# A change to a kernel

A Trainium2 kernel in Tile for eight cores. Each change is traced through the code before it is run; then its result is given, and at the end why.

## The inputs

From the reference program:

~~~python
D_MODEL = 1024
BATCH = 1
SEQ = 256
DEPTH = 1
CHUNK = 64
Q_BLOCK = 128
A_HEADS = 8
A_HEAD_DIM = 64
A_WIDTH = A_HEADS * A_HEAD_DIM
IDX_HEADS = 8
IDX_DIM = 64
IDX_TOPK_MAX = 256
B_HEADS = 4
B_QK_DIM = 64
B_V_DIM = 128
B_QK_WIDTH = B_HEADS * B_QK_DIM
B_WIDTH = B_HEADS * B_V_DIM
MIX_WIDTH = A_WIDTH + B_WIDTH
IN_WIDTH = 3 * A_WIDTH + IDX_HEADS * IDX_DIM + IDX_DIM + IDX_HEADS + 2 * B_QK_WIDTH + 2 * B_WIDTH
REL_BUCKETS = 32
REL_MAX_DIST = 128
N_EXPERTS = 32
TOP_K = 4
D_FF = 1024
SWIGLU_LIMIT = 7.0
SWIGLU_ALPHA = 1.702
ROPE_BASE = 10000.0
RMS_EPS = 1e-5
LN_EPS = 1e-6
kernel_name = "hybrid_dsa_retention_moe_block"
_drawn_inputs = setup_float32
def setup_float32(seed: int = 0) -> dict:
    key = jax.random.key(0)
    ks = jax.random.split(key, 16)
    f32 = jnp.float32
    def nrm(k, shape, scale):
        return jax.random.normal(k, shape, f32) * scale
    return {
        "x": nrm(ks[0], (BATCH, SEQ, D_MODEL), 1.0),
        "norm1_gain": 1.0 + nrm(ks[1], (DEPTH, D_MODEL), 0.02),
        "w_in": nrm(ks[2], (DEPTH, D_MODEL, IN_WIDTH), D_MODEL ** -0.5),
        "rel_bias": nrm(ks[3], (REL_BUCKETS, A_HEADS), 0.5),
        "idx_k_ln_gain": 1.0 + nrm(ks[4], (DEPTH, IDX_DIM), 0.02),
        "idx_k_ln_bias": nrm(ks[5], (DEPTH, IDX_DIM), 0.02),
        "ret_gn_gain": 1.0 + nrm(ks[6], (DEPTH, B_WIDTH), 0.02),
        "w_out": nrm(ks[7], (DEPTH, MIX_WIDTH, D_MODEL), MIX_WIDTH ** -0.5),
        "norm2_gain": 1.0 + nrm(ks[8], (DEPTH, D_MODEL), 0.02),
        "w_router": nrm(ks[9], (DEPTH, D_MODEL, N_EXPERTS), D_MODEL ** -0.5),
        "b_router": nrm(ks[10], (DEPTH, N_EXPERTS), 0.01),
        "w_mlp1": nrm(ks[11], (DEPTH, N_EXPERTS, D_MODEL, 2 * D_FF), D_MODEL ** -0.5),
        "b_mlp1": nrm(ks[12], (DEPTH, N_EXPERTS, 2 * D_FF), 0.01),
        "w_mlp2": nrm(ks[13], (DEPTH, N_EXPERTS, D_FF, D_MODEL), D_FF ** -0.5),
        "b_mlp2": nrm(ks[14], (DEPTH, N_EXPERTS, D_MODEL), 0.01),
        "final_gain": 1.0 + nrm(ks[15], (D_MODEL,), 0.02),
    }
def setup_float32(seed=0):
    import zlib
    import numpy as np
    out = dict(_drawn_inputs(seed))
    spreads = {}
    factors = {'b_mlp1': 8.0, 'b_mlp2': 8.0, 'final_gain': 2.863}
    for name, (base, spread) in spreads.items():
        noise = np.random.default_rng([zlib.crc32(name.encode()), seed]).standard_normal(out[name].shape)
        drawn = base * np.exp(spread * noise) if base else spread * noise
        out[name] = jnp.asarray(drawn.astype(out[name].dtype))
    for name, factor in factors.items():
        out[name] = (out[name] * factor).astype(out[name].dtype)
    return out
def setup_inputs():
    return {k: jnp.asarray(v).astype(jnp.bfloat16) for k, v in setup_float32(0).items()}
~~~

## The kernel

This version passes the check below. Parts that the changes do not touch are left out, as marked.

~~~python
from contextlib import ExitStack
import numpy as np
from concourse import mybir
import concourse.bass as bass
F16 = mybir.dt.float16
F32 = mybir.dt.float32
I32 = mybir.dt.int32
BF = mybir.dt.bfloat16
AF = mybir.ActivationFunctionType
OP = mybir.AluOpType
AX = mybir.AxisListType
CORES = ("core_a", "core_b", "hbm")
WINDOW = 1280
CAP = 64
GROUPS = [list(range(8))]
SYNC = mybir.DependencyInfo(mybir.DependencyClass.Sync, mybir.DependencyReason.DATA)
def input_shard_spec():
    return {
        "rel_bias": (None, CORES),
        "ret_gn_gain": (None, CORES),
        "w_out": (None, None, CORES),
        "w_router": (None, CORES, None),
        "w_mlp1": (None, CORES, None, None),
        "b_mlp1": (None, CORES, None),
        "w_mlp2": (None, CORES, None, None),
        "b_mlp2": (None, CORES, None),
    }
def _bucket(rel):
    n = abs(rel)
    b = 16 if rel > 0 else 0
    if n < 8:
        return b + n
    for i, lim in enumerate((12, 16, 23, 32, 46, 64, 91)):
        if n < lim:
            return b + 8 + i
    return b + 15
def _tables():
    inv = (1.0 / (np.float32(10000.0) ** np.linspace(0.0, 1.0, 32, dtype=np.float32))).astype(np.float32)
    ang = np.arange(256, dtype=np.float32)[:, None] * inv[None, :]
# ... lines 40 to 59 left out
def kernel(tc, ins, outs):
    nc = tc.nc
    V, S, G, PE = nc.vector, nc.scalar, nc.gpsimd, nc.tensor
# ... lines 63 to 69 left out
    x = ins["x"][0]
    def ev(i, out, in_, scale=None):
        if i % 2 == 0:
            if scale is None:
                V.tensor_copy(out, in_)
            else:
                V.tensor_scalar(out, in_, scale, None, OP.mult)
        else:
            if scale is None:
                S.activation(out, in_, AF.Copy)
            else:
                S.activation(out, in_, AF.Copy, scale=scale)
    with (
        tc.tile_pool(name="big", bufs=1) as big,
        tc.tile_pool(name="keep", bufs=1) as keep,
        tc.tile_pool(name="dr", bufs=1, space=bass.MemoryType.DRAM) as dr,
        ExitStack() as early_pools,
    ):
        ch = early_pools.enter_context(tc.tile_pool(name="ch", bufs=1))
        R0, R3 = 0, 32768 * 3 + 32768
        off = [R3]
        def early(shape, dt, name):
            n = int(np.prod(shape[1:])) * mybir.dt.size(dt)
            t = big.tile(shape, dt, name=name, offset=off[0])
            off[0] += (n + 31) // 32 * 32
            assert off[0] <= R3 + 32768, name
            return t
# ... lines 97 to 108 left out
        def load(dst, src, size):
            i = nc.sync.dma_start(out=dst, in_=src)
            stream.append((i, size))
            tot = size
            for j in range(len(stream) - 2, -1, -1):
                tot += stream[j][1]
                if tot > WINDOW:
                    tc.add_manual_dep(i.ins, stream[j][0].ins.name, SYNC, reason="stream window")
                    break
# ... lines 118 to 120 left out
        hot = ch.tile([32, 384], F16, name="hot")
        G.dma_start(out=hot[:], in_=hot_d[:, :])
        rb = ch.tile([32, 1], BF, name="rb")
        G.dma_start(out=rb[:], in_=ins["rel_bias"][:, :])
        prm = ch.tile([10, 128], BF, name="prm")
        S.dma_start(out=prm[0:8, :], in_=ins["norm1_gain"][0].rearrange("(k p) -> k p", p=128))
        S.dma_start(out=prm[8:9, :], in_=bass.AP(ins["idx_k_ln_gain"][:].tensor, 0, [[64, 1], [0, 2], [1, 64]]))
        S.dma_start(out=prm[9:10, :], in_=bass.AP(ins["idx_k_ln_bias"][:].tensor, 0, [[64, 1], [0, 2], [1, 64]]))
        load(widx[:], w_in[:, :, bass.ds(1536 + pid * 64, 64)], 240)
        load(wkw[:], w_in[:, :, 2048:2120], 260)
        for (m, j, base, st) in ((0, 0, 0, None), (1, 0, 512, None), (0, 1, 2120, 2), (1, 1, 2376, 2)):
            o = base + (pid * 64 if st is None else (pid // 2) * 64)
            load(wqk[:, :, m, j, :], w_in[:, :, bass.ds(o, 64)], 240)
        for j, o in enumerate((1024 + pid * 64, 2632 + pid * 64, 2632 + (pid // 2) * 128 + 64 - (pid % 2) * 64, 3144 + pid * 64)):
            load(wv[:, :, j, :], w_in[:, :, bass.ds(o, 64)], 240)
        cst = keep.tile([128, 576], F16, name="cst")
        ident, flip, tri, blk, iota = (cst[:, 0:128], cst[:, 128:256], cst[:, 256:384], cst[:, 384:512], cst[:, 512:576])
        one = keep.tile([128, 128], F16, name="one")
        G.memset(one[:], 1.0)
        G.affine_select(ident, one[:], [[1, 128]], OP.is_equal, 0.0, base=0, channel_multiplier=-1)
        G.affine_select(flip, one[:], [[1, 128]], OP.is_equal, 0.0, base=-127, channel_multiplier=1)
        G.affine_select(tri, one[:], [[1, 128]], OP.is_ge, 0.0, base=0, channel_multiplier=-1)
        G.affine_select(blk.rearrange("p (a b) -> p a b", b=4), one[:].rearrange("p (a b) -> p a b", b=4), [[4, 32], [0, 4]], OP.is_ge, 0.0, base=3, channel_multiplier=-1)
        G.affine_select(blk.rearrange("p (a b) -> p a b", b=4), blk.rearrange("p (a b) -> p a b", b=4), [[-4, 32], [0, 4]], OP.is_ge, 0.0, base=0, channel_multiplier=1)
        G.iota(iota, [[1, 64]], base=1, channel_multiplier=0, allow_small_or_imprecise_dtypes=True)
        rope = ch.tile([128, 576], F16, name="rope")
        G.dma_start(out=rope[64:128, :], in_=rope_d[:, :])
        gng = ch.tile([128, 64], BF, name="gng")
        G.dma_start(out=gng[:], in_=ins["ret_gn_gain"][0].partition_broadcast(128))
        dec = ch.tile([128, 256], F16, name="dec")
        G.dma_start(out=dec[:], in_=dec_d[bass.ds(pid // 2, 1)].rearrange("o p n -> p (o n)"))
        wo = ch.tile([128, 8, 128], BF, name="wo")
        load(wo[:], ins["w_out"][0].rearrange("(p b) d -> p b d", b=8), 256)
        xs = ch.tile([128, 2, 128], BF, name="xs")
        G.tensor_copy(xs[:], xt[:, :, bass.ds(pid * 128, 128)])
        wr = ch.tile([128, 32], BF, name="wr")
        G.dma_start(out=wr[:], in_=ins["w_router"][0])
        br = keep.tile([128, 32], BF, name="br")
        G.dma_start(out=br[:], in_=ins["b_router"][0].partition_broadcast(128))
        b1 = keep.tile([4, 2048], BF, name="b1")
        G.dma_start(out=b1[:], in_=ins["b_mlp1"][0])
        prm2 = ch.tile([9, 128], BF, name="prm2")
        G.dma_start(out=prm2[0:8, :], in_=ins["norm2_gain"][0].rearrange("(k p) -> k p", p=128))
        G.dma_start(out=prm2[8:9, :], in_=ins["norm2_gain"][0].rearrange("(k p) -> k p", p=128)[bass.ds(pid, 1), :])
        b2 = keep.tile([4, 1024], BF, name="b2")
        G.dma_start(out=b2[:], in_=ins["b_mlp2"][0])
        sel = keep.tile([4, 256], F16, name="sel")
        G.dma_start(out=sel[:], in_=sel_d[:, :])
        PIECES = ((0, 512), (512, 256), (768, 256))
        selq = keep.tile([4, 128], F16, name="selq")
        G.affine_select(selq[:].rearrange("p (a b) -> p a b", b=4), one[0:4].rearrange("p (a b) -> p a b", b=4), [[0, 32], [1, 4]], OP.is_equal, 0.0, base=0, channel_multiplier=-1)
        fgq = keep.tile([4, 256], BF, name="fgq")
        gf = keep.tile([128, 256], F32, name="gf")
        fgt = ins["final_gain"][:].tensor
        for (c0, w) in PIECES:
            G.dma_start(out=fgq[:, c0 // 4:(c0 + w) // 4], in_=bass.AP(fgt, c0, [[w // 4, 4], [1, w // 4]]))
        w1, w2 = {}, {}
        for e, o in ((0, 0), (1, 32768), (2, 98304)):
            t = big.tile([128, 8, 2048], BF, name=f"w1_{e}", offset=o)
            w1[e] = [t[:, :, 512 * n:512 * n + 512] for n in range(4)]
        for e, o in ((0, 65536), (1, 65536 + 16384), (2, 0), (3, 16384)):
            w2[e] = None
        def wsrc(name, e):
            return ins[name][0, e].rearrange("(k p) f -> p k f", p=128)
        def load_rows(dst, src, width, per):
            for k in range(0, 8, per):
                load(dst[:, k:k + per, :], src[:, k:k + per, :], per * width // 4)
        def load_halves(dst, src):
            for n in range(4):
                load_rows(dst[n], src[:, :, 512 * n:512 * n + 512], 512, 2)
        load_halves(w1[0], wsrc("w_mlp1", 0))
        load_halves(w1[1], wsrc("w_mlp1", 1))
        for e, o in ((0, 65536), (1, 65536 + 16384)):
            w2[e] = big.tile([128, 8, 1024], BF, name=f"w2_{e}", offset=o)
            load_rows(w2[e], wsrc("w_mlp2", e), 1024, 1)
        pkf = keep.tile([128, 2, 81], F32, name="pk")
        pkall = keep.tile([128, 8, 162], F32, name="pkall")
        pk = pkf[:].bitcast(F16)
        with (
            tc.tile_pool(name="ps", bufs=8, space=bass.MemoryType.PSUM) as ps,
            tc.collective(replica_groups=GROUPS, shared_outs=[qiT[:], mixall[:], pkall[:]], sems=3) as cc,
        ):
            sem_q, sem_m, sem_p = cc.sems
            def bank(shape, dt, name):
                return ps.tile(shape, dt, name=name, tag="b")
            identb = ch.tile([128, 128], BF, name="identb")
            V.tensor_copy(identb[:], ident)
            ep = ch.tile([128, 3], F32, name="ep")
# ... lines 209 to 211 left out
            prmf = ch.tile([128, 10], F32, name="prmf")
            gn1f, lngf = prmf[:, 0:8], prmf[:, 8:10]
            prmf2 = keep.tile([128, 9], F32, name="prmf2")
            gn2f, gn2of = prmf2[:, 0:8], prmf2[:, 8:9]
            def warm(n, pool, **kw):
                pw = pool.tile([128, 512], F32, name="pw", **kw)
                for i in range(n):
                    PE.matmul(pw[:], ident, cst[:, 0:512], start=True, stop=True)
            pu = bank([1, 384], F32, "pu")
            rbh = ch.tile([32, 1], F16, name="rbh")
            V.tensor_copy(rbh[:], rb[:])
            PE.matmul(pu[:], rbh[:], hot[:], start=True, stop=True)
            us = ch.tile([1, 384], F16, name="us")
            V.tensor_copy(us[:], pu[:])
            ud = dr.tile([1, 384], F16, name="ud")
            G.dma_start(out=ud[:], in_=us[:])
            tf = ch.tile([128, 256], F16, name="tf")
            uda = ud[:]
            G.dma_start(out=tf[:], in_=bass.AP(uda.tensor, uda.offset, [[1, 128], [1, 256]]))
            ss = ch.tile([128, 2], F32, name="ss")
            rs = ch.tile([128, 2], F32, name="rs")
# ... lines 233 to 250 left out
            qim = ch.tile([64, 192], F16, name="qim")
            kin = ch.tile([128, 2, 64], F16, name="kin")
            kiT = ch.tile([64, 256], F16, name="kiT")
            wi = ch.tile([128, 2, 8], F16, name="wi")
            kst = ch.tile([128, 2, 6], F32, name="kst")
            kmv = ch.tile([128, 2, 2], F32, name="kmv")
            krs = ch.tile([128, 2], F32, name="krs")
# ... lines 258 to 261 left out
            inc = cc.remote_dma_broadcast_einops(qiT[:], qim[:], remote_sem=sem_q, repeat="R p f -> S p R f")
            cc.wait_inc(sem_q, inc, acquire=[qiT[:]])
            pki = bank([128, 2, 72], F32, "pki")
            for t in range(2):
# ... lines 266 to 275 left out
            dwA = ch.tile([128, 8, 128], F16, name="dwA")
            dwB = ch.tile([128, 8, 64], F16, name="dwB")
# ... lines 278 to 283 left out
            qkT = ch.tile([128, 2, 256], F16, name="qkT")
# ... lines 285 to 289 left out
            t1 = ch.tile([128, 512], F16, name="t1")
            G.tensor_tensor(t1[64:128, :].rearrange("p (a b) -> p a b", a=2), qkT[64:128], rope[64:128, 0:256].unsqueeze(1).to_broadcast([64, 2, 256]), OP.mult)
            rA = big.tile([128, 8, 256], F16, name="rA", offset=oht)
            rB = ch.tile([128, 8, 128], F16, name="rB")
# ... lines 294 to 318 left out
            WA = ch.tile([128, 256], F32, name="WA")
            WB = ch.tile([128, 128], F32, name="WB")
# ... lines 321 to 326 left out
            rq = ch.tile([128, 2, 256], F16, name="rq")
            t2 = ch.tile([128, 512], F16, name="t2")
            V.tensor_tensor(t2[64:128, :].rearrange("p (a b) -> p a b", a=2), prt[64:128, :].rearrange("p (a b) -> p a b", a=2), rope[64:128, 256:512].unsqueeze(1).to_broadcast([64, 2, 256]), OP.mult)
            G.tensor_tensor(rq[64:128].rearrange("p a b -> p (a b)"), t1[64:128, :], t2[64:128, :], OP.add)
            vt = ch.tile([128, 2, 192], F16, name="vt")
            gg = ch.tile([128, 2, 64], F32, name="gg")
            sg = ch.tile([128, 2, 64], F32, name="sg")
# ... lines 334 to 346 left out
            m8 = ch.tile([128, 16, 8], F32, name="m8")
            lg = ch.tile([128, 384], F32, name="lg")
            ex = ch.tile([128, 384], F16, name="ex")
            mx = ch.tile([128, 2], F32, name="mx")
            sm = ch.tile([128, 2], F32, name="sm")
            pl = bank([128, 384], F32, "pl")
            def probs(t, W, a, b):
                V.tensor_scalar(lg[:, a:b], W[:], -1e35, 1e30, OP.is_lt, OP.mult)
                V.scalar_tensor_tensor(lg[:, a:b], lg[:, a:b], -1e30, pl[:, a:b], OP.add, OP.add)
                V.tensor_reduce(mx[:, t:t + 1], lg[:, a:b], AX.X, OP.max, negate=True)
                S.activation(ex[:, a:b], lg[:, a:b], AF.Exp, bias=mx[:, t:t + 1], accum_out=sm[:, t:t + 1])
# ... lines 358 to 363 left out
            sT = ch.tile([128, 384], F16, name="sT")
# ... lines 365 to 373 left out
            yst = ch.tile([128, 2, 6], F32, name="yst")
            ymv = ch.tile([128, 2, 2], F32, name="ymv")
            yrs = ch.tile([128, 2], F32, name="yrs")
            yn = ch.tile([128, 2, 64], F32, name="yn")
# ... lines 378 to 386 left out
            mt = ch.tile([128, 2, 128], F16, name="mt")
# ... lines 388 to 392 left out
            eT = ch.tile([128, 3, 128], F16, name="eT")
# ... lines 394 to 400 left out
            wrg = ch.tile([128, 32], F16, name="wrg")
# ... lines 402 to 418 left out
            mine = ch.tile([128, 256], F16, name="mine")
            V.tensor_copy(mine[:], pm[:])
            inc = 0
            for h in range(2):
                inc += cc.remote_dma_broadcast_einops(mixall[64 * h:64 * h + 64], mine[64 * h:64 * h + 64], remote_sem=sem_m, repeat="R (a b) f -> S (R a) b f", sizes={"b": 8})
            cc.wait_inc(sem_m, inc, acquire=[mixall[:]])
            warm(10, ps, tag="b")
            px = bank([128, 2, 128], F32, "px")
# ... lines 427 to 434 left out
            x1T = ch.tile([128, 256], F16, name="x1T")
# ... lines 436 to 440 left out
            sq = ch.tile([128, 128], F32, name="sq")
# ... lines 442 to 444 left out
            inc = cc.remote_dma_broadcast_einops(pkall[:], pkf[:].rearrange("p t c -> p (t c)"), remote_sem=sem_p, repeat="R p f -> S p R f")
            cc.wait_inc(sem_p, inc, acquire=[pkall[:]])
            warm(26, ps, tag="b")
        early_pools.close()
        w1[3] = []
        for n in range(4):
            w1[3].append(big.tile([128, 8, 512], BF, name=f"w1_3_{n}", offset=R3 + 8192 * n)[:])
            for e in (2, 3):
                load_rows(w1[e][n], wsrc("w_mlp1", e)[:, :, 512 * n:512 * n + 512], 512, 2)
        with (
            tc.tile_pool(name="mo", bufs=1) as mo,
            tc.tile_pool(name="pz", bufs=1, space=bass.MemoryType.PSUM) as pz,
        ):
            pv4 = pkall[:].bitcast(F16).rearrange("p r (t c) -> p r t c", t=2)
            pvf = pkall[:].rearrange("p r (t c) -> p t c r", t=2)
            red = mo.tile([128, 2, 33], F32, name="red")
            V.tensor_reduce(red[:, :, 0:32], pv4[:, :, :, 128:160].rearrange("p r t c -> p t c r"), AX.X, OP.add)
            V.tensor_reduce(red[:, :, 32], pvf[:, :, 80, :], AX.X, OP.add)
            ep2 = mo.tile([128, 1], F32, name="ep2")
            V.memset(ep2[:], 1e-5)
            rs2 = mo.tile([128, 2], F32, name="rs2")
            S.activation(rs2[:], red[:, :, 32], AF.Ln, scale=1.0 / 1024, bias=ep2[:])
            S.activation(rs2[:], rs2[:], AF.Exp, scale=-0.5)
            lo = mo.tile([128, 2, 32], F32, name="lo")
            for t in range(2):
                V.scalar_tensor_tensor(lo[:, t, :], red[:, t, 0:32], rs2[:, t:t + 1], br[:], OP.mult, OP.add)
            t8 = mo.tile([128, 2, 8], F32, name="t8")
            for t in range(2):
                V.max(t8[:, t, :], lo[:, t, :])
            msk = mo.tile([128, 2, 32], F32, name="msk")
            V.tensor_tensor(msk[:], lo[:], t8[:, :, 3:4].to_broadcast([128, 2, 32]), OP.is_ge)
            mown = mo.tile([128, 2, 4], F16, name="mown")
            V.tensor_copy(mown[:], msk[:, :, bass.ds(pid * 4, 4)])
            ppos = pz.tile([128, 2, 4], F32, name="ppos", tag="t", bufs=2)
            PE.matmul(ppos[:, 0, :], tri, mown[:, 0, :], start=True, stop=True)
            PE.matmul(ppos[:, 1, :], one[:], mown[:, 0, :], start=True, stop=False)
            PE.matmul(ppos[:, 1, :], tri, mown[:, 1, :], start=False, stop=True)
            warm(6, pz, tag="t", bufs=2)
            cnt = mo.tile([128, 1], F32, name="cnt")
            V.tensor_reduce(cnt[:], ppos[:, 1, :], AX.X, OP.max)
            cnti = mo.tile([128, 1], I32, name="cnti")
            V.tensor_copy(cnti[:], cnt[:])
            ET = mybir.EngineType
            QS = [ET.PE, ET.DVE, ET.Activation, ET.Pool, ET.SP]
            most = nc.values_load(cnti[127:128, 0:1], engines=QS, min_val=0, max_val=256)
            tc.mark_branch_hint_location("past", hint=most >> 8, engines=QS[1:])
            pos = mo.tile([128, 2, 4], F32, name="pos")
            V.tensor_tensor(pos[:], ppos[:], mown[:], OP.mult)
            P = mo.tile([128, 2, 4, 64], F16, name="P")
            P1 = mo.tile([128, 8, 64], F16, name="P1")
# ... lines 495 to 497 left out
            hg = mo.tile([128, 8, 256], F16, name="hg")
            for r2 in range(4):
                ph = pz.tile([128, 2, 256], F32, name="ph", tag="t", bufs=2)
                for i in range(2):
                    for t in range(2):
                        PE.matmul(ph[:, i, :], pv4[:, 2 * r2 + i, t, 0:128], P[:, t].rearrange("p e s -> p (e s)"), start=t == 0, stop=t == 1)
                for i in range(2):
                    r = 2 * r2 + i
                    ev(r, hg[:, r, :], ph[:, i, :], gn2f[:, r:r + 1])
            ex4 = mo.tile([128, 2, 32], F32, name="ex4")
            nm = mo.tile([128, 2], F32, name="nm")
            V.tensor_scalar(nm[:], t8[:, :, 0], -1.0, None, OP.mult)
            gs = mo.tile([128, 2], F32, name="gs")
# ... lines 511 to 515 left out
            cmb = mo.tile([128, 2, 4], F32, name="cmb")
            for t in range(2):
                V.tensor_scalar(cmb[:, t, :], ex4[:, t, bass.ds(pid * 4, 4)], gs[:, t:t + 1], None, OP.mult)
            cmh = mo.tile([128, 2, 4], F16, name="cmh")
            V.tensor_copy(cmh[:], cmb[:])
            Pg = mo.tile([128, 2, 4, 64], F16, name="Pg")
            G.tensor_tensor(Pg[:].rearrange("p t e s -> p (t e) s"), P1[:], cmb[:].rearrange("p t e -> p (t e)").unsqueeze(2).to_broadcast([128, 8, 64]), OP.mult)
            pgT = mo.tile([128, 2, 2, 128], F16, name="pgT")
            pg = pz.tile([128, 2, 2, 128], F16, name="pg", tag="t", bufs=2)
            for pr in range(2):
                for t in range(2):
                    PE.transpose(pg[:, pr, t, :], Pg[:, t, 2 * pr:2 * pr + 2, :].rearrange("p e s -> p (e s)"), ident)
            V.tensor_copy(pgT[:], pg[:])
            cT = mo.tile([4, 2, 128], F16, name="cT")
            pc = pz.tile([4, 2, 128], F16, name="pc", tag="t", bufs=2)
            for t in range(2):
                PE.transpose(pc[:, t, :], cmh[:, t, :], ident)
            V.tensor_copy(cT[:], pc[:])
            id8 = mo.tile([128, 128], F16, name="id8")
            V.tensor_scalar(id8[:], ident, 0.125, None, OP.mult)
            blkf = mo.tile([128, 128], F32, name="blkf")
            V.tensor_copy(blkf[:], blk)
            last = []
            def swiglu(z, dst, tmp=None):
                zz = z[:].rearrange("p (f two) -> p f two", two=2)
                gl, ln, sg2 = tmp or [mo.tile([128, 256], F16, name=q, tag=q, bufs=2) for q in ("gl", "ln", "sg2")]
                V.tensor_scalar(gl[:], zz[:, :, 0], 7.0, None, OP.min)
                last[:] = [S.activation(sg2[:], gl[:], AF.Sigmoid, scale=1.702)]
                V.tensor_scalar(ln[:], zz[:, :, 1], 7.0, -7.0, OP.min, OP.max)
                V.tensor_tensor(gl[:], gl[:], sg2[:], OP.mult)
                V.scalar_tensor_tensor(dst, ln[:], 1.0, gl[:], OP.add, OP.mult)
            def up(pr):
                es = (2 * pr, 2 * pr + 1)
                act = mo.tile([128, 1024], F16, name="act", tag="act", bufs=2)
                aT = mo.tile([128, 8, 128], F16, name="aT", tag="aT", bufs=2)
                def turn(n):
                    pa = pz.tile([128, 2, 128], F16, name="pa", tag="t", bufs=2)
                    for j in range(2):
                        PE.transpose(pa[:, j, :], act[:, 256 * n + 128 * j:256 * n + 128 * j + 128], ident)
                    ev(n, aT[:, 2 * n:2 * n + 2, :], pa[:])
                for n in range(4):
                    z = pz.tile([128, 512], F32, name="z", tag="z", bufs=2)
                    sl = slice(512 * n, 512 * n + 512)
                    PE.matmul(z[:], sel[:, 128 * pr:128 * pr + 128], b1[:, sl], start=True, stop=False)
                    for k in range(8):
                        for i, e in enumerate(es):
                            mm = PE.matmul(z[64 * i:64 * i + 64, :], hg[:, k, 64 * e:64 * e + 64], w1[e][n][:, k, :], start=False, stop=k == 7)
                    if pr == 0 and n == 3:
                        with tc.issue_after(mm.ins):
                            tc.mark_branch_hint_location("past", hint=most >> 8, engines=QS[:1])
                    if n:
                        turn(n - 1)
                    swiglu(z, act[:, 256 * n:256 * n + 256])
                turn(3)
                return aT
            aT0 = up(0)
            for e, o in ((2, 0), (3, 16384)):
                w2[e] = big.tile([128, 8, 1024], BF, name=f"w2_{e}", offset=o)
# ... lines 574 to 580 left out
            def down(y, aT, pr, c0, w):
                for j in range(8):
                    for i in range(2):
                        PE.matmul(y[64 * i:64 * i + 64, c0:c0 + w], aT[:, j, 64 * i:64 * i + 64], w2[2 * pr + i][:, j, c0:c0 + w], start=j == 0, stop=j == 7)
            yb0 = mo.tile([128, 1024], F16, name="yb0")
            yb = mo.tile([128, 1024], F16, name="yb")
            y = pz.tile([128, 1024], F32, name="y", tag="y")
            for hf in range(2):
                down(y, aT0, 0, 512 * hf, 512)
                ev(hf, yb0[:, 512 * hf:512 * hf + 512], y[:, 512 * hf:512 * hf + 512])
            with tc.If(most < CAP + 1, preferred_fallthrough_block=False, label="past") as fits:
                pass
            with fits.Else():
                o = 32768 + 12288
                st = big.tile([128, 8, 512], BF, name="st", offset=o)
                hTa = big.tile([128, 8, 256], F16, name="hTa", offset=o + 8192)
                acf = big.tile([128, 2, 1024], F16, name="acf", offset=o + 12288)
                aTf = big.tile([128, 8, 256], F16, name="aTf", offset=o + 16384)
                zf = [pz.tile([128, 512], F32, name="zf", tag="z", bufs=2) for _ in range(2)]
                paf = pz.tile([128, 2, 128], F16, name="paf", tag="t", bufs=2)
                tmp = [mo.tile([128, 256], F16, name=f"tmp{i}") for i in range(3)]
                dg = mo.tile([128, 2, 128], F16, name="dg")
                for t in range(2):
                    V.tensor_scalar(dg[:, t, :], ident, rs2[:, t:t + 1], None, OP.mult)
                ov = mo.tile([128, 2, 4], F32, name="ov")
                V.tensor_scalar(ov[:], pos[:], CAP + 0.5, 8.0, OP.is_gt, OP.mult)
                V.tensor_tensor(ov[:], ov[:], cmb[:], OP.mult)
                for r in range(8):
                    z = zf[r % 2]
# ... lines 610 to 612 left out
                ove = mo.tile([128, 2], F32, name="ove")
                selx = mo.tile([4, 128], F16, name="selx")
                with tc.For_i(0, 4, 1) as e:
# ... lines 616 to 626 left out
                    for j in range(8):
                        for t in range(2):
                            PE.transpose(paf[:, t, :], acf[:, t, 128 * j:128 * j + 128], ident)
                        V.tensor_copy(aTf[:, j, :], paf[:].rearrange("p t c -> p (t c)"))
                    with tc.For_i(0, 2, 1) as hf:
                        G.dma_start(out=st[:], in_=ins["w_mlp2"][0, bass.ds(e, 1), :, bass.ds(hf * 512, 512)].rearrange("o (k p) f -> p (o k) f", p=128))
                        for t in range(2):
                            z = zf[t]
                            for j in range(8):
                                PE.matmul(z[:], aTf[:, j, 128 * t:128 * t + 128], st[:, j, :], start=j == 0, stop=j == 7)
                            xr = pv4[:, bass.ds(hf * 4, 4), t, 0:128]
                            V.scalar_tensor_tensor(xr, z[:].rearrange("p (r c) -> p r c", c=128), ove[:, t:t + 1], xr, OP.mult, OP.add)
            def base(o, t, hf):
                PE.matmul(o, id8[:], pv4[:, 4 * hf:4 * hf + 4, t, 0:128], start=True, stop=False)
                PE.matmul(o, cT[:, t, :], b2[:, 512 * hf:512 * hf + 512], start=False, stop=False)
                PE.matmul(o, pgT[:, 0, t, :], yb0[:, 512 * hf:512 * hf + 512], start=False, stop=True)
            poa = pz.tile([128, 2, 512], F32, name="poa", tag="p")
            for t in range(2):
                base(poa[:, t, :], t, 0)
            aT1 = up(1)
            pre = S.preload_act_table_set("natural_log_exp_and_others")
            tc.add_manual_dep(pre.ins, last[0].ins.name, mybir.DependencyInfo(mybir.DependencyClass.NoSync, mybir.DependencyReason.DATA), reason="table after the last sigmoid")
            pgf = pz.tile([128, 256], F32, name="pgf", tag="t", bufs=2)
            PE.matmul(pgf[:], selq[:], fgq[:], start=True, stop=True)
            V.tensor_copy(gf[:], pgf[:])
            pob = []
            for t in range(2):
                o = pz.tile([128, 512], F32, name="pob", tag="z", bufs=2)
                base(o[:], t, 1)
                pob.append(o)
            pf = pz.tile([128, 256], F32, name="pf", tag="t", bufs=2)
            yp, recv, fall = [], [], []
            off2 = 32768
            for n, (c0, w) in enumerate(PIECES):
                yp.append(big.tile([128, 2, w], F16, name=f"yp{n}", offset=off2))
                recv.append(big.tile([128, 8, w // 4], F16, name=f"recv{n}", offset=off2 + 4 * w))
                fall.append(big.tile([128, 2, w], BF, name=f"fall{n}", offset=off2 + 8 * w))
                off2 += 12 * w
            y = pz.tile([128, 1024], F32, name="y", tag="y")
            with tc.collective(replica_groups=GROUPS, shared_outs=[r[:] for r in recv] + [f[:] for f in fall], sems=6) as cc:
                sems = cc.sems
                incs = []
                def arrive(n):
                    cc.wait_inc(sems[n], incs[n], acquire=[recv[n][:]])
                for n, (c0, w) in enumerate(PIECES):
                    down(y, aT1, 1, c0, w)
                    ev(0, yb[:, c0:c0 + w // 2], y[:, c0:c0 + w // 2])
                    ev(1, yb[:, c0 + w // 2:c0 + w], y[:, c0 + w // 2:c0 + w])
                    for t in range(2):
                        o = poa[:, t, :] if n == 0 else pob[t][:, c0 - 512:c0 - 512 + w]
                        PE.matmul(o, pgT[:, 1, t, :], yb[:, c0:c0 + w], start=False, stop=True, skip_group_check=True)
                        ev(t, yp[n][:, t, :], o)
                    incs.append(cc.remote_dma_broadcast_einops(recv[n][:], yp[n][:], remote_sem=sems[n], rearrange="R (S a) t (q c) -> S (a t q) R c", sizes={"q": 4}))
                    if n:
                        arrive(n - 1)
                arrive(2)
                for n, (c0, w) in enumerate(PIECES):
                    for r in range(8):
                        PE.matmul(pf[:, c0 // 4:(c0 + w) // 4], ident, recv[n][:, r, :], start=r == 0, stop=r == 7)
                fs = mo.tile([128, 1], F32, name="fs")
                fj = mo.tile([128, 256], F16, name="fj")
                S.activation(fj[:], pf[:], AF.Square, accum_out=fs[:])
                pfs = pz.tile([128, 1], F32, name="pfs", tag="t", bufs=2)
                PE.matmul(pfs[:], blkf[:], fs[:], start=True, stop=True)
                fr = mo.tile([128, 1], F32, name="fr")
                S.activation(fr[:], pfs[:], AF.Ln, scale=1.0 / 1024, bias=ep2[:])
                S.activation(fr[:], fr[:], AF.Exp, scale=-0.5)
                fo = mo.tile([128, 256], BF, name="fo")
                V.scalar_tensor_tensor(fo[:], pf[:], fr[:], gf[:], OP.mult, OP.mult)
                for n, (c0, w) in enumerate(PIECES):
                    incs.append(cc.remote_dma_broadcast_einops(fall[n][:], fo[:, c0 // 4:(c0 + w) // 4], remote_sem=sems[3 + n], repeat="R (a t q) c -> S (R a) t (q c)", sizes={"q": 4, "t": 2}))
                for n in range(3):
                    cc.wait_inc(sems[3 + n], incs[3 + n], acquire=[fall[n][:]])
            for n, (c0, w) in enumerate(PIECES):
                (nc.sync if n % 2 == 0 else S).dma_start(out=outs[0][0].rearrange("(p t) d -> p t d", t=2)[:, :, c0:c0 + w], in_=fall[n][:])
~~~

## The check

Each version is built for the chip and then run in the instruction-level simulator with its race detector on. The run must end, and the outputs must be finite and agree with the reference within bounds. A version can fail by a data race, a semaphore race, a deadlock, NaN or inf, wrong values, a read of memory that it has not written, or a refusal by the build. The simulator fills memory that was never written with NaN and refuses most reads of bytes that still belong to an earlier tile. Tile gives a tile its slot at its first write; tiles of one tag take their slots in the order in which the code first writes them, while other ready work may be reordered; a deadlock over slots is found when the kernel is built.

## Change 1, to the kernel above

~~~diff
--- before.py
+++ after.py
@@ -133,15 +133,13 @@
             load(wqk[:, :, m, j, :], w_in[:, :, bass.ds(o, 64)], 240)
         for j, o in enumerate((1024 + pid * 64, 2632 + pid * 64, 2632 + (pid // 2) * 128 + 64 - (pid % 2) * 64, 3144 + pid * 64)):
             load(wv[:, :, j, :], w_in[:, :, bass.ds(o, 64)], 240)
-        cst = keep.tile([128, 576], F16, name="cst")
-        ident, flip, tri, blk, iota = (cst[:, 0:128], cst[:, 128:256], cst[:, 256:384], cst[:, 384:512], cst[:, 512:576])
+        cst = keep.tile([128, 448], F16, name="cst")
+        ident, flip, tri, iota = (cst[:, 0:128], cst[:, 128:256], cst[:, 256:384], cst[:, 384:448])
         one = keep.tile([128, 128], F16, name="one")
         G.memset(one[:], 1.0)
         G.affine_select(ident, one[:], [[1, 128]], OP.is_equal, 0.0, base=0, channel_multiplier=-1)
         G.affine_select(flip, one[:], [[1, 128]], OP.is_equal, 0.0, base=-127, channel_multiplier=1)
         G.affine_select(tri, one[:], [[1, 128]], OP.is_ge, 0.0, base=0, channel_multiplier=-1)
-        G.affine_select(blk.rearrange("p (a b) -> p a b", b=4), one[:].rearrange("p (a b) -> p a b", b=4), [[4, 32], [0, 4]], OP.is_ge, 0.0, base=3, channel_multiplier=-1)
-        G.affine_select(blk.rearrange("p (a b) -> p a b", b=4), blk.rearrange("p (a b) -> p a b", b=4), [[-4, 32], [0, 4]], OP.is_ge, 0.0, base=0, channel_multiplier=1)
         G.iota(iota, [[1, 64]], base=1, channel_multiplier=0, allow_small_or_imprecise_dtypes=True)
         rope = ch.tile([128, 576], F16, name="rope")
         G.dma_start(out=rope[64:128, :], in_=rope_d[:, :])
@@ -216,7 +214,7 @@
             def warm(n, pool, **kw):
                 pw = pool.tile([128, 512], F32, name="pw", **kw)
                 for i in range(n):
-                    PE.matmul(pw[:], ident, cst[:, 0:512], start=True, stop=True)
+                    PE.matmul(pw[:, 0:448], ident, cst[:], start=True, stop=True)
             pu = bank([1, 384], F32, "pu")
             rbh = ch.tile([32, 1], F16, name="rbh")
             V.tensor_copy(rbh[:], rb[:])
@@ -455,8 +453,14 @@
             tc.tile_pool(name="mo", bufs=1) as mo,
             tc.tile_pool(name="pz", bufs=1, space=bass.MemoryType.PSUM) as pz,
         ):
+            po = pz.tile([128, 2, 1024], F32, name="po", tag="po")
+            id8 = mo.tile([128, 128], F16, name="id8")
+            V.tensor_scalar(id8[:], ident, 0.125, None, OP.mult)
             pv4 = pkall[:].bitcast(F16).rearrange("p r (t c) -> p r t c", t=2)
             pvf = pkall[:].rearrange("p r (t c) -> p t c r", t=2)
+            for t in range(2):
+                for hf in range(2):
+                    PE.matmul(po[:, t, 512 * hf:512 * hf + 512], id8[:], pv4[:, 4 * hf:4 * hf + 4, t, 0:128], start=True, stop=True)
             red = mo.tile([128, 2, 33], F32, name="red")
             V.tensor_reduce(red[:, :, 0:32], pv4[:, :, :, 128:160].rearrange("p r t c -> p t c r"), AX.X, OP.add)
             V.tensor_reduce(red[:, :, 32], pvf[:, :, 80, :], AX.X, OP.add)
@@ -475,11 +479,11 @@
             V.tensor_tensor(msk[:], lo[:], t8[:, :, 3:4].to_broadcast([128, 2, 32]), OP.is_ge)
             mown = mo.tile([128, 2, 4], F16, name="mown")
             V.tensor_copy(mown[:], msk[:, :, bass.ds(pid * 4, 4)])
-            ppos = pz.tile([128, 2, 4], F32, name="ppos", tag="t", bufs=2)
+            ppos = pz.tile([128, 2, 4], F32, name="ppos", tag="t")
             PE.matmul(ppos[:, 0, :], tri, mown[:, 0, :], start=True, stop=True)
             PE.matmul(ppos[:, 1, :], one[:], mown[:, 0, :], start=True, stop=False)
             PE.matmul(ppos[:, 1, :], tri, mown[:, 1, :], start=False, stop=True)
-            warm(6, pz, tag="t", bufs=2)
+            warm(4, pz, tag="y")
             cnt = mo.tile([128, 1], F32, name="cnt")
             V.tensor_reduce(cnt[:], ppos[:, 1, :], AX.X, OP.max)
             cnti = mo.tile([128, 1], I32, name="cnti")
@@ -497,7 +501,7 @@
                 V.tensor_scalar(P[:, t].rearrange("p e s -> p (e s)"), P1[:, 4 * t:4 * t + 4, :].rearrange("p e s -> p (e s)"), rs2[:, t:t + 1], None, OP.mult)
             hg = mo.tile([128, 8, 256], F16, name="hg")
             for r2 in range(4):
-                ph = pz.tile([128, 2, 256], F32, name="ph", tag="t", bufs=2)
+                ph = pz.tile([128, 2, 256], F32, name="ph", tag="z", bufs=2)
                 for i in range(2):
                     for t in range(2):
                         PE.matmul(ph[:, i, :], pv4[:, 2 * r2 + i, t, 0:128], P[:, t].rearrange("p e s -> p (e s)"), start=t == 0, stop=t == 1)
@@ -521,20 +525,16 @@
             Pg = mo.tile([128, 2, 4, 64], F16, name="Pg")
             G.tensor_tensor(Pg[:].rearrange("p t e s -> p (t e) s"), P1[:], cmb[:].rearrange("p t e -> p (t e)").unsqueeze(2).to_broadcast([128, 8, 64]), OP.mult)
             pgT = mo.tile([128, 2, 2, 128], F16, name="pgT")
-            pg = pz.tile([128, 2, 2, 128], F16, name="pg", tag="t", bufs=2)
+            pg = pz.tile([128, 2, 2, 128], F16, name="pg", tag="t")
             for pr in range(2):
                 for t in range(2):
                     PE.transpose(pg[:, pr, t, :], Pg[:, t, 2 * pr:2 * pr + 2, :].rearrange("p e s -> p (e s)"), ident)
             V.tensor_copy(pgT[:], pg[:])
             cT = mo.tile([4, 2, 128], F16, name="cT")
-            pc = pz.tile([4, 2, 128], F16, name="pc", tag="t", bufs=2)
+            pc = pz.tile([4, 2, 128], F16, name="pc", tag="y")
             for t in range(2):
                 PE.transpose(pc[:, t, :], cmh[:, t, :], ident)
             V.tensor_copy(cT[:], pc[:])
-            id8 = mo.tile([128, 128], F16, name="id8")
-            V.tensor_scalar(id8[:], ident, 0.125, None, OP.mult)
-            blkf = mo.tile([128, 128], F32, name="blkf")
-            V.tensor_copy(blkf[:], blk)
             last = []
             def swiglu(z, dst, tmp=None):
                 zz = z[:].rearrange("p (f two) -> p f two", two=2)
@@ -544,15 +544,18 @@
                 V.tensor_scalar(ln[:], zz[:, :, 1], 7.0, -7.0, OP.min, OP.max)
                 V.tensor_tensor(gl[:], gl[:], sg2[:], OP.mult)
                 V.scalar_tensor_tensor(dst, ln[:], 1.0, gl[:], OP.add, OP.mult)
-            def up(pr):
+            pgf = pz.tile([128, 256], F32, name="pgf", tag="t")
+            PE.matmul(pgf[:], selq[:], fgq[:], start=True, stop=True)
+            V.tensor_copy(gf[:], pgf[:])
+            pa = pz.tile([128, 2, 2, 128], F16, name="pa", tag="t")
+            def up(pr, between=None):
                 es = (2 * pr, 2 * pr + 1)
                 act = mo.tile([128, 1024], F16, name="act", tag="act", bufs=2)
                 aT = mo.tile([128, 8, 128], F16, name="aT", tag="aT", bufs=2)
                 def turn(n):
-                    pa = pz.tile([128, 2, 128], F16, name="pa", tag="t", bufs=2)
                     for j in range(2):
-                        PE.transpose(pa[:, j, :], act[:, 256 * n + 128 * j:256 * n + 128 * j + 128], ident)
-                    ev(n, aT[:, 2 * n:2 * n + 2, :], pa[:])
+                        PE.transpose(pa[:, n % 2, j, :], act[:, 256 * n + 128 * j:256 * n + 128 * j + 128], ident)
+                    ev(n, aT[:, 2 * n:2 * n + 2, :], pa[:, n % 2])
                 for n in range(4):
                     z = pz.tile([128, 512], F32, name="z", tag="z", bufs=2)
                     sl = slice(512 * n, 512 * n + 512)
@@ -565,6 +568,8 @@
                             tc.mark_branch_hint_location("past", hint=most >> 8, engines=QS[:1])
                     if n:
                         turn(n - 1)
+                    if between:
+                        between(n)
                     swiglu(z, act[:, 256 * n:256 * n + 256])
                 turn(3)
                 return aT
@@ -581,29 +586,38 @@
             def down(y, aT, pr, c0, w):
                 for j in range(8):
                     for i in range(2):
-                        PE.matmul(y[64 * i:64 * i + 64, c0:c0 + w], aT[:, j, 64 * i:64 * i + 64], w2[2 * pr + i][:, j, c0:c0 + w], start=j == 0, stop=j == 7)
+                        PE.matmul(y[64 * i:64 * i + 64, 0:w], aT[:, j, 64 * i:64 * i + 64], w2[2 * pr + i][:, j, c0:c0 + w], start=j == 0, stop=j == 7)
             yb0 = mo.tile([128, 1024], F16, name="yb0")
             yb = mo.tile([128, 1024], F16, name="yb")
-            y = pz.tile([128, 1024], F32, name="y", tag="y")
-            for hf in range(2):
+            def first(hf):
+                y = pz.tile([128, 512], F32, name="y", tag="y")
                 down(y, aT0, 0, 512 * hf, 512)
-                ev(hf, yb0[:, 512 * hf:512 * hf + 512], y[:, 512 * hf:512 * hf + 512])
+                ev(hf, yb0[:, 512 * hf:512 * hf + 512], y[:])
+            def between(n):
+                if n == 0:
+                    first(1)
+                elif n == 1:
+                    for t in range(2):
+                        for hf in range(2):
+                            o = po[:, t, 512 * hf:512 * hf + 512]
+                            PE.matmul(o, cT[:, t, :], b2[:, 512 * hf:512 * hf + 512], start=False, stop=True, skip_group_check=True)
+                            PE.matmul(o, pgT[:, 0, t, :], yb0[:, 512 * hf:512 * hf + 512], start=False, stop=True, skip_group_check=True)
+            first(0)
             with tc.If(most < CAP + 1, preferred_fallthrough_block=False, label="past") as fits:
                 pass
             with fits.Else():
-                o = 32768 + 12288
+                o = 32768 + 8704
                 st = big.tile([128, 8, 512], BF, name="st", offset=o)
                 hTa = big.tile([128, 8, 256], F16, name="hTa", offset=o + 8192)
                 acf = big.tile([128, 2, 1024], F16, name="acf", offset=o + 12288)
                 aTf = big.tile([128, 8, 256], F16, name="aTf", offset=o + 16384)
                 zf = [pz.tile([128, 512], F32, name="zf", tag="z", bufs=2) for _ in range(2)]
-                paf = pz.tile([128, 2, 128], F16, name="paf", tag="t", bufs=2)
                 tmp = [mo.tile([128, 256], F16, name=f"tmp{i}") for i in range(3)]
                 dg = mo.tile([128, 2, 128], F16, name="dg")
                 for t in range(2):
                     V.tensor_scalar(dg[:, t, :], ident, rs2[:, t:t + 1], None, OP.mult)
                 ov = mo.tile([128, 2, 4], F32, name="ov")
-                V.tensor_scalar(ov[:], pos[:], CAP + 0.5, 8.0, OP.is_gt, OP.mult)
+                V.tensor_scalar(ov[:], pos[:], CAP + 0.5, None, OP.is_gt)
                 V.tensor_tensor(ov[:], ov[:], cmb[:], OP.mult)
                 for r in range(8):
                     z = zf[r % 2]
@@ -626,76 +640,90 @@
                             swiglu(z, acf[:, t, bass.ds(n * 256, 256)], tmp)
                     for j in range(8):
                         for t in range(2):
-                            PE.transpose(paf[:, t, :], acf[:, t, 128 * j:128 * j + 128], ident)
-                        V.tensor_copy(aTf[:, j, :], paf[:].rearrange("p t c -> p (t c)"))
+                            PE.transpose(pa[:, 0, t, :], acf[:, t, 128 * j:128 * j + 128], ident)
+                        V.tensor_copy(aTf[:, j, :], pa[:, 0].rearrange("p t c -> p (t c)"))
                     with tc.For_i(0, 2, 1) as hf:
                         G.dma_start(out=st[:], in_=ins["w_mlp2"][0, bass.ds(e, 1), :, bass.ds(hf * 512, 512)].rearrange("o (k p) f -> p (o k) f", p=128))
                         for t in range(2):
                             z = zf[t]
                             for j in range(8):
                                 PE.matmul(z[:], aTf[:, j, 128 * t:128 * t + 128], st[:, j, :], start=j == 0, stop=j == 7)
-                            xr = pv4[:, bass.ds(hf * 4, 4), t, 0:128]
-                            V.scalar_tensor_tensor(xr, z[:].rearrange("p (r c) -> p r c", c=128), ove[:, t:t + 1], xr, OP.mult, OP.add)
-            def base(o, t, hf):
-                PE.matmul(o, id8[:], pv4[:, 4 * hf:4 * hf + 4, t, 0:128], start=True, stop=False)
-                PE.matmul(o, cT[:, t, :], b2[:, 512 * hf:512 * hf + 512], start=False, stop=False)
-                PE.matmul(o, pgT[:, 0, t, :], yb0[:, 512 * hf:512 * hf + 512], start=False, stop=True)
-            poa = pz.tile([128, 2, 512], F32, name="poa", tag="p")
-            for t in range(2):
-                base(poa[:, t, :], t, 0)
-            aT1 = up(1)
+                            xr = po[:, t, bass.ds(hf * 512, 512)]
+                            V.scalar_tensor_tensor(xr, z[:], ove[:, t:t + 1], xr, OP.mult, OP.add)
+            aT1 = up(1, between)
             pre = S.preload_act_table_set("natural_log_exp_and_others")
             tc.add_manual_dep(pre.ins, last[0].ins.name, mybir.DependencyInfo(mybir.DependencyClass.NoSync, mybir.DependencyReason.DATA), reason="table after the last sigmoid")
-            pgf = pz.tile([128, 256], F32, name="pgf", tag="t", bufs=2)
-            PE.matmul(pgf[:], selq[:], fgq[:], start=True, stop=True)
-            V.tensor_copy(gf[:], pgf[:])
-            pob = []
-            for t in range(2):
-                o = pz.tile([128, 512], F32, name="pob", tag="z", bufs=2)
-                base(o[:], t, 1)
-                pob.append(o)
-            pf = pz.tile([128, 256], F32, name="pf", tag="t", bufs=2)
+            pf = pz.tile([128, 256], F32, name="pf", tag="t")
             yp, recv, fall = [], [], []
             off2 = 32768
+            def late(shape, dt, name):
+                nonlocal off2
+                t = big.tile(shape, dt, name=name, offset=off2)
+                off2 += (int(np.prod(shape[1:])) * mybir.dt.size(dt) + 31) // 32 * 32
+                return t
             for n, (c0, w) in enumerate(PIECES):
-                yp.append(big.tile([128, 2, w], F16, name=f"yp{n}", offset=off2))
-                recv.append(big.tile([128, 8, w // 4], F16, name=f"recv{n}", offset=off2 + 4 * w))
-                fall.append(big.tile([128, 2, w], BF, name=f"fall{n}", offset=off2 + 8 * w))
-                off2 += 12 * w
-            y = pz.tile([128, 1024], F32, name="y", tag="y")
+                recv.append(late([128, 8, w // 4], F16, f"recv{n}"))
+                fall.append(late([128, 2, w], F16, f"fall{n}") if n < 2 else late([128, 2, 4, w // 8 + 3], F32, f"fall{n}"))
+            assert off2 <= 32768 + 8704
+            off2 = 32768 + 8704
+            for n, (c0, w) in enumerate(PIECES):
+                yp.append(late([128, 2, w], F16, f"yp{n}"))
+            ob = late([128, 2, 1024], BF, "ob")
+            fo = [mo.tile([128, 128], F16, name="fo0"), mo.tile([128, 64], F16, name="fo1"), mo.tile([128, 35], F32, name="fo2")]
+            fj = mo.tile([128, 128], F16, name="fj")
+            sh = {"q": 4, "t": 2}
             with tc.collective(replica_groups=GROUPS, shared_outs=[r[:] for r in recv] + [f[:] for f in fall], sems=6) as cc:
                 sems = cc.sems
-                incs = []
-                def arrive(n):
-                    cc.wait_inc(sems[n], incs[n], acquire=[recv[n][:]])
-                for n, (c0, w) in enumerate(PIECES):
+                incs = {}
+                def piece(n):
+                    c0, w = PIECES[n]
+                    y = pz.tile([128, 512], F32, name="y", tag="z" if n else "y", bufs=2 if n else 1)
                     down(y, aT1, 1, c0, w)
-                    ev(0, yb[:, c0:c0 + w // 2], y[:, c0:c0 + w // 2])
-                    ev(1, yb[:, c0 + w // 2:c0 + w], y[:, c0 + w // 2:c0 + w])
+                    ev(0, yb[:, c0:c0 + w // 2], y[:, 0:w // 2])
+                    ev(1, yb[:, c0 + w // 2:c0 + w], y[:, w // 2:w])
                     for t in range(2):
-                        o = poa[:, t, :] if n == 0 else pob[t][:, c0 - 512:c0 - 512 + w]
+                        o = po[:, t, c0:c0 + w]
                         PE.matmul(o, pgT[:, 1, t, :], yb[:, c0:c0 + w], start=False, stop=True, skip_group_check=True)
                         ev(t, yp[n][:, t, :], o)
-                    incs.append(cc.remote_dma_broadcast_einops(recv[n][:], yp[n][:], remote_sem=sems[n], rearrange="R (S a) t (q c) -> S (a t q) R c", sizes={"q": 4}))
-                    if n:
-                        arrive(n - 1)
-                arrive(2)
-                for n, (c0, w) in enumerate(PIECES):
+                def send(n):
+                    incs[n] = cc.remote_dma_broadcast_einops(recv[n][:], yp[n][:], remote_sem=sems[n], rearrange="R (S a) t (q c) -> S (a t q) R c", sizes={"q": 4})
+                def reduce(n):
+                    c0, w = PIECES[n]
+                    sl = slice(c0 // 4, (c0 + w) // 4)
+                    cc.wait_inc(sems[n], incs[n], acquire=[recv[n][:]])
                     for r in range(8):
-                        PE.matmul(pf[:, c0 // 4:(c0 + w) // 4], ident, recv[n][:, r, :], start=r == 0, stop=r == 7)
-                fs = mo.tile([128, 1], F32, name="fs")
-                fj = mo.tile([128, 256], F16, name="fj")
-                S.activation(fj[:], pf[:], AF.Square, accum_out=fs[:])
-                pfs = pz.tile([128, 1], F32, name="pfs", tag="t", bufs=2)
-                PE.matmul(pfs[:], blkf[:], fs[:], start=True, stop=True)
-                fr = mo.tile([128, 1], F32, name="fr")
-                S.activation(fr[:], pfs[:], AF.Ln, scale=1.0 / 1024, bias=ep2[:])
-                S.activation(fr[:], fr[:], AF.Exp, scale=-0.5)
-                fo = mo.tile([128, 256], BF, name="fo")
-                V.scalar_tensor_tensor(fo[:], pf[:], fr[:], gf[:], OP.mult, OP.mult)
-                for n, (c0, w) in enumerate(PIECES):
-                    incs.append(cc.remote_dma_broadcast_einops(fall[n][:], fo[:, c0 // 4:(c0 + w) // 4], remote_sem=sems[3 + n], repeat="R (a t q) c -> S (R a) t (q c)", sizes={"q": 4, "t": 2}))
+                        PE.matmul(pf[:, sl], ident, recv[n][:, r, :], start=r == 0, stop=r == 7)
+                    S.activation(fj[:, 0:w // 4], pf[:, sl], AF.Square, accum_out=fo[2][:, 32 + n:33 + n])
+                    V.tensor_tensor(fo[n][:] if n < 2 else fo[2][:].bitcast(F16)[:, 0:64], pf[:, sl], gf[:, sl], OP.mult)
+                def share(n):
+                    if n < 2:
+                        incs[3 + n] = cc.remote_dma_broadcast_einops(fall[n][:], fo[n][:], remote_sem=sems[3 + n], repeat="R (a t q) c -> S (R a) t (q c)", sizes=sh)
+                    else:
+                        incs[5] = cc.remote_dma_broadcast_einops(fall[2][:], fo[2][:], remote_sem=sems[5], repeat="R (a t q) c -> S (R a) t q c", sizes=sh)
+                piece(0)
+                send(0)
+                piece(1)
+                send(1)
+                reduce(0)
+                share(0)
+                piece(2)
+                reduce(1)
+                share(1)
+                send(2)
+                reduce(2)
+                share(2)
                 for n in range(3):
                     cc.wait_inc(sems[3 + n], incs[3 + n], acquire=[fall[n][:]])
-            for n, (c0, w) in enumerate(PIECES):
-                (nc.sync if n % 2 == 0 else S).dma_start(out=outs[0][0].rearrange("(p t) d -> p t d", t=2)[:, :, c0:c0 + w], in_=fall[n][:])
+                fs = mo.tile([128, 2], F32, name="fs")
+                fr = mo.tile([128, 2], F32, name="fr")
+                V.tensor_reduce(fs[:], fall[2][:, :, :, 32:35], AX.XY, OP.add)
+                S.activation(fr[:], fs[:], AF.Ln, scale=1.0 / 1024, bias=ep2[:])
+                S.activation(fr[:], fr[:], AF.Exp, scale=-0.5)
+                for t in range(2):
+                    V.tensor_scalar(ob[:, t, 0:512], fall[0][:, t, :], fr[:, t:t + 1], None, OP.mult)
+                    S.activation(ob[:, t, 512:768], fall[1][:, t, :], AF.Copy, scale=fr[:, t:t + 1])
+                for t in range(2):
+                    V.tensor_scalar(ob[:, t, 768:1024].rearrange("p (q c) -> p q c", q=4), fall[2][:, t].bitcast(F16)[:, :, 0:64], fr[:, t:t + 1], None, OP.mult)
+            og = outs[0][0].rearrange("(p t) d -> p t d", t=2)
+            nc.sync.dma_start(out=og[:, :, 0:512], in_=ob[:, :, 0:512])
+            S.dma_start(out=og[:, :, 512:1024], in_=ob[:, :, 512:1024])
~~~

### Trace

1. Hunks in order.
 - `cst` goes from 576 to 448 columns, `blk` and its two selects go, and `iota` moves to 384:448.
 - `warm` writes 448 columns.
 - `po` [128,2,1024] F32 is new. `id8` moves up, and four matmuls into `po` start early.
 - `ppos`, `pg` and `pgf` use tag `t` with one slot. `warm(4)` and `pc` use tag `y`, and `ph` uses tag `z`.
 - `blkf` goes, one `pa` tile replaces a tile per turn, and `up` gains `between`.
 - `down` writes columns 0:w, and `first(hf)` is split.
 - In the Else: new offset `o`, no factor 8, sums go into `po`.
 - Tail: per-piece reduce and share, `fo`/`fall` in F16 plus an F32 carrier, normalisation after the gather.

2. Constants. ident 0:128, flip 128:256, tri 256:384 and iota 384:448 fill 448 columns, all written by Pool. `PE.matmul(pw[:, 0:448], ident, cst[:], ...)` therefore reads written bytes, and iota reaches only 64. The printed uses of `blk` were its selects and `blkf`; both are gone, as is the `pfs` matmul that used `blkf`. Some lines are left out and not judged.

3. PSUM banks at 2 KiB. `po` is 8 KiB, 4 banks; `t` 1; `z` 2; `y` 1. The total is 8 of 8, so it fits.

4. Does one slot for `t` deadlock? First writes run ppos, pg, pgf, pa, pf. `pos` reads ppos last, and pg depends on pos through P1 and Pg. `V.tensor_copy(pgT[:], pg[:])` frees pg, and the copy to `gf` frees pgf. pa is first written in `turn(0)` of `up(0)` and last read in `turn(3)` of `up(1)`. pf is first written in `reduce(0)`, after that. No holder waits for a successor.

5. Tag `y`: pw, pc, first(0), first(1), piece 0. Each is drained by a copy before the next is needed, and pw has no reader. Tag `z`: ph four times, `up(0)` four, zf two, `up(1)` four, pieces 1 and 2. In `up(1)` trip 0, z0 is held while `between(0)` takes the `y` slot, already freed by `ev(0, yb0...)`; then swiglu drains z0. Trips 1 to 3 alternate the two slots. aT0 stays live through first(1), and `aT` has two slots. No cycle.

6. Accumulation in `po`. Each (t,hf) pair is exactly one bank. The first matmul has `start=True` over 128 partitions and 512 columns, so all bits are set there. No other start reaches those banks. `between(1)` adds bias and yb0 with `start=False`; both halves of yb0 exist by then, from first(0) before the If and first(1) in trip 0. Piece n adds the second pair's term. The sum is the old one: 0.125 times eight pv4 blocks, bias, two expert pairs. The Trainium skill's PSUM page says a flagless matmul adds where the bit is set and that VectorE writes leave bits alone, so an Else write in between is also kept.

7. Bank sharing. In piece 2, PE writes `po[:, t, 768:1024]` while piece 1's copy may read 512:768 of that bank; likewise reduce(1) writes pf beside readers of reduce(0), and Square and the gain product both read pf. These are same-tile, same-bank pairs on different engines, which Tile orders. pf's `start` at r=0 clears bits across the bank, but earlier slices are finished and their data stays.

8. The Else. `po` starts at the scaled sum, so the 8.0 that offset id8's 0.125 must go, and it does. Offset 41472 plus 20480 ends at 61952, inside w1_1's old range 32768 to 65536, whose last readers are in `up(0)`. The new line is `V.scalar_tensor_tensor(xr, z[:], ove[:, t:t + 1], xr, OP.mult, OP.add)`, with z and `xr = po[...]` both in PSUM. The skill's PSUM page states that VectorE takes at most one PSUM tensor input: a second is read as zeros, with no error. The Else result would thus lose the accumulated `po`. That is a real fault on this path.

9. Is that path taken? The Else needs `most` above 64. With 256 tokens and 4 of 32 experts, the mean is 32 per expert; independent choice gives a deviation near sqrt(256·0.125·0.875)=5.3, so 65 lies about six deviations out. Router weights are Gaussian of equal scale and `b_router` is 0.01, so the gain over 32 is modest unless tokens share a strong direction. Skipping is the likely case, though the count is not computable by hand. The instruction is still built; the page speaks of silent zeros rather than a refusal, and whether a builder check exists is not shown. This stays open as a build risk.

10. Late SBUF. recv takes 2048+1024+1024=4096 bytes; fall takes 2048, 1024 and 2·4·35·4=1120. The sum is 8288, below the asserted 8704. yp (4096) and ob (4096) cover 41472 to 49664, exactly the Else tile `st`; they are written after it and before being read. The remotely written recv and fall keep clear of every Else tile.

11. Layout. Send puts (a,t,q) on 16·2·4=128 partitions. `selq` maps partition p to row p mod 4, and fgq row q holds gain c0+q·w/4+c, so `gf[:, sl]` matches pf. fo widths are 128 and 64. fo[2] is 35 F32: F16 view 0:64 occupies F32 columns 0:32, and sums sit in columns 32, 33, 34. All 35 are written before `share(2)`. A received row is [2,4,35]; `AX.XY` over 32:35 adds 4 quarters × 3 pieces for each t, all 1024 columns. The bitcast gives [4,70], and 0:64 fills ob 768:1024 with q-major columns. Pieces 0 and 1 flatten (q c) likewise.

12. Numerics. Square is taken from pf before the gain, its accumulator is F32, and Ln and Exp use the same 1/1024 and epsilon. Multiplying by the gain first and by fr later commutes; F16 holds the values and rounds finer than the BF16 output. `AF.Copy` with a [128,1] scale is legal on ScalarE.

13. Semaphores. sems[0..2] each meet one send and sems[3..5] one share, each with one wait. Order is send 0, send 1, wait 0, share 0, wait 1, share 1, send 2, wait 2, share 2. Wait 0 needs all cores' send 0, which precedes any wait; wait 1 the same. Send 2 follows shares needing only waits 0 and 1. Induction closes the cycle question, and none of these semaphores is shared by two of a core's broadcasts.

14. Names. `late` uses `nonlocal off2`, assigned in `kernel`. `between` closes over cT, pgT, b2, po, yb0, all set before `up(1)`. `pre` still follows the last sigmoid.

15. Weighing. The one concrete fault is the two-PSUM-operand instruction, confined to the overflow branch that is most likely skipped here. It fails only if the builder rejects it, or if an expert draws over 64 tokens. On the executed path, the riskiest access is fo[2]'s mixed F16/F32 carrier, closed by `fall[2][:, :, :, 32:35]` and the 0:64 view. The forecast is a pass, with build refusal as the main alternative.

Verdict before the run: it passes the check (chance of passing: 68 in 100).

### Result

The version was refused by the build.

~~~text
AssertionError: scalar_tensor_tensor: in0 and in1 cannot both be in PSUM; an instruction reads at most one non-scalar input from PSUM (copy one to SBUF first)
~~~

## Trying a fix

Step 8 already found this fault. The message's `in0` is `z[:]`, a `zf` tile, and its `in1` is `xr`, now a slice of `po`; both are PSUM. Step 9 left refusal open. Untaken arms are built too, so the product's input needs an SBUF copy.

~~~diff
--- before.py
+++ after.py
@@ -612,4 +612,5 @@
                 acf = big.tile([128, 2, 1024], F16, name="acf", offset=o + 12288)
                 aTf = big.tile([128, 8, 256], F16, name="aTf", offset=o + 16384)
+                zs = big.tile([128, 512], F32, name="zs", offset=o + 20480)
                 zf = [pz.tile([128, 512], F32, name="zf", tag="z", bufs=2) for _ in range(2)]
                 tmp = [mo.tile([128, 256], F16, name=f"tmp{i}") for i in range(3)]
@@ -650,5 +651,6 @@
                                 PE.matmul(z[:], aTf[:, j, 128 * t:128 * t + 128], st[:, j, :], start=j == 0, stop=j == 7)
                             xr = po[:, t, bass.ds(hf * 512, 512)]
-                            V.scalar_tensor_tensor(xr, z[:], ove[:, t:t + 1], xr, OP.mult, OP.add)
+                            V.tensor_copy(zs[:], z[:])
+                            V.scalar_tensor_tensor(xr, zs[:], ove[:, t:t + 1], xr, OP.mult, OP.add)
             aT1 = up(1, between)
             pre = S.preload_act_table_set("natural_log_exp_and_others")
~~~

Each of the two Vector instructions now has one PSUM tensor input, and `zs` keeps F32. Its 2048 bytes run from 61952 to 64000, after `aTf`, below `w2_0` at 65536, and clear of `recv`, `fall`, `yp` and `ob`. It takes no PSUM slot. `po` keeps its accumulation. The remaining risk is a fault in the new tail or in the early sums that the refusal hid; the trace's counts there hold, so a pass is likely. Chance of passing: 77 in 100.

The patched version passed the check.

The run confirms the cure: the version builds and passes, though the patched version was not run on a chip. It does not show that the simulated run entered the Else, so the values the patched accumulate leaves in `po` may be untested. The early sums in `po` stay; the product no longer reads `z` straight from PSUM, and each accumulate costs one more Vector instruction.

## Why change 1 failed

The deciding rule is that one VectorE instruction takes at most one tensor input from PSUM. It is stated by the Trainium skill's PSUM page and by the message; the per-partition scalar `ove` does not count. In the passing kernel `xr` was a slice of `pv4`, which views `pkall`, a tile of the SBUF pool `keep`, so only `z` was in PSUM.

On a chip. The build refuses this version, so no program exists and nothing reaches a chip.

The trace in hindsight. Step 8 found the instruction, its two PSUM operands and the rule. Steps 9 and 15 went wrong in weighing them. Step 9 asked "Is that path taken?" and estimated tokens per expert, which cannot matter to a legality check made as the instruction is built. Step 15 then called the fault "confined to the overflow branch that is most likely skipped here" and ranked a pass first.

What the verdict assumed without checking is that the builder would accept the operand pair, although step 9 had noted that "The instruction is still built" and had left a build risk open. The check counts a refusal by the build as a failure. The printed Else emits its body whatever `most` turns out to be.

The trace named no second fault, and the run showed none.

To carry over. When a change moves an accumulator from SBUF to PSUM, check every VectorE instruction that reads it for another tensor input already in PSUM. Do this in branches that are unlikely to run as well, because their instructions are built too.
